# A change to a kernel

A Trainium2 kernel in Tile. Each change is traced through the code before it is run; then its result is given, and at the end why.

## The inputs

From the reference program:

~~~python
D_MODEL = 1024
BATCH = 1
SEQ = 512
DEPTH = 2
N_MIXERS = 2
N_GLA = (DEPTH + 1) // 2
N_NSA = DEPTH // 2
NORM_EPS = 1e-6
ROPE_THETA = 10000.0
NEG = -1e30
BIG = 1e9
GLA_HEADS = 4
GLA_DK = D_MODEL // 2 // GLA_HEADS
GLA_DV = D_MODEL // GLA_HEADS
GLA_QK = GLA_HEADS * GLA_DK
GLA_V = GLA_HEADS * GLA_DV
GLA_GATE_RANK = 16
GLA_GATE_NORMALIZER = 16.0
GLA_CHUNK = 64
GLA_IN = 2 * GLA_QK + GLA_V + GLA_GATE_RANK + GLA_V
NSA_HEADS = 16
NSA_GROUPS = 4
NSA_HPG = NSA_HEADS // NSA_GROUPS
NSA_DH = D_MODEL // NSA_HEADS
NSA_Q = NSA_HEADS * NSA_DH
NSA_KV = NSA_GROUPS * NSA_DH
CMP_BLOCK = 32
CMP_STRIDE = 16
CMP_HIDDEN = 256
SEL_BLOCK = 64
SEL_TOP = 16
WINDOW = 512
Q_BLOCK = 64
NSA_IN = NSA_Q + 6 * NSA_KV + 3 * NSA_HEADS + NSA_Q
DEPTH_2 = 1
N_HEADS = 16
HEAD_DIM = D_MODEL // N_HEADS
D_ATTN = N_HEADS * HEAD_DIM
BLOCK_Q = 128
SB_SCALE = HEAD_DIM ** -0.5
POOL_WINDOWS = (2, 4, 8, 16)
N_POOL_GROUPS = len(POOL_WINDOWS)
D_POOL = D_MODEL
IN_COLS = sum(SPLITS)
def setup_inputs(seed=0):
    out = dict(first_inputs(seed))
    for name, value in second_inputs(seed + 1).items():
        if name != "x":
            out[name + "_2"] = value
    return out
def setup_inputs(seed=0):
    import zlib
    import numpy as np
    out = dict(_drawn_inputs(seed))
    spreads = {}
    factors = {'gla_b_gk': 7.328,
     'nsa_b_gate': 8.0,
     'nsa_pe_k': 8.0,
     'nsa_pe_v': 2.81,
     'norm_gain_2': 8.0,
     'b_ada_2': 8.0,
     'pool_scale_2': 8.0}
    for name, (base, spread) in spreads.items():
        noise = np.random.default_rng([zlib.crc32(name.encode()), seed]).standard_normal(out[name].shape)
        drawn = base * np.exp(spread * noise) if base else spread * noise
        out[name] = __import__('jax').numpy.asarray(drawn.astype(out[name].dtype))
    for name, factor in factors.items():
        out[name] = (out[name] * factor).astype(out[name].dtype)
    return out
~~~

## The kernel

This version passes the check below. Parts that the changes do not touch are left out, as marked.

~~~python
import math
from contextlib import ExitStack
import numpy as np
import concourse.bass as bass
import concourse.tile as tile
from concourse import mybir
from concourse.masks import make_identity
from concourse._compat import with_exitstack
F32 = mybir.dt.float32
F32R = mybir.dt.float32r
BF16 = mybir.dt.bfloat16
I32 = mybir.dt.int32
AF = mybir.ActivationFunctionType
ALU = mybir.AluOpType
AX = mybir.AxisListType
P = 128
T = 512
D = 1024
KC = D // P
NB = T // P
EPS = 1e-6
NEG = -1e30
WINDOWS = (2, 4, 8, 16)
def nsa_steps(q_at, z_at):
    seq = [("q", 0), ("p", 0), ("cmp", 0)]
    for n in range(16):
        if n < 15:
            seq.append(("p", n + 1))
        seq.append(("pv", n))
        for g in range(4):
            if g < 3 and n == 4 * g + q_at:
                seq.append(("q", g + 1))
            if n == 4 * g + 3 and g < 3:
                seq.append(("cmp", g + 1))
            if n == min(4 * g + z_at, 15):
                seq.append(("z", g))
    return seq
SB_SLOTS = (
    ((0, 0), (("q", 1, 0), ("q", 1, 1))),
    ((0, 1), (("k", 1, 0), ("k", 1, 1))),
    ((1, 0), (("za", 0, 0), ("za", 0, 1), ("q", 2, 0))),
    ((1, 1), (("q", 2, 1), ("k", 2, 0), ("k", 2, 1))),
    ((2, 0), (("v", 2, 0), ("v", 2, 1), ("q", 3, 0))),
    ((2, 1), (("q", 3, 1), ("k", 3, 0), ("k", 3, 1))),
    ((3, 0), (("v", 3, 0), ("v", 3, 1), ("za", 1, 0))),
    ((3, 1), (("za", 1, 1), ("za", 2, 0), ("za", 2, 1))),
    (None, (("za", 3, 0), ("za", 3, 1))),
    (None, (("u", 0, 0), ("u", 0, 1))),
)
Z_FIRST = ((0, 0), (0, 1), (2, 1), (3, 0), (3, 1))
BANKS = {"pj": 2, "sc": 3, "tr": 2, "pv": 1}
BND = ((0, 2), (1, 3))
NSA_STEPS = nsa_steps(2, 7)
VEC = {}
_n = 0
for _name, _w in (("pre0", 8), ("post0", 8), ("pre1", 8), ("post1", 8), ("gain2", 8), ("pscale", 8),
# ... lines 57 to 59 left out
NVEC = _n
@with_exitstack
def tile_kernel(ctx, tc, xT, pos, vecs, w_gla, w_glr, w_gk, w_gla_out, w_nsa, w_tok, w_nsa_out, b_gate,
                pe_k, pe_v, ck1, cv1, ck2, cv2, cvec, w_ada, w_in2, pool_w, w_ba, w_bb, w_o2, out, dbg=None):
    nc = tc.nc
    V, S, G, TE = nc.vector, nc.scalar, nc.gpsimd, nc.tensor
    cp = ctx.enter_context(tc.tile_pool(name="consts", bufs=1))
    wp = ctx.enter_context(tc.tile_pool(name="weights", bufs=2))
    dp = ctx.enter_context(tc.tile_pool(name="dram", bufs=1, space=bass.MemoryType.DRAM))
    ps = ctx.enter_context(tc.tile_pool(name="psum", bufs=2, space=bass.MemoryType.PSUM))
    def f32(ap):
        return ap.bitcast(F32)
    def f32r(ap):
        return ap.bitcast(F32R)
    def dump(name, ap):
        if dbg is not None and name in dbg:
            nc.sync.dma_start(dbg[name], ap)
    S.preload_act_table_set("natural_log_exp_and_others")
    x = cp.tile([P, KC, T], F32, name="x")
    vec = cp.tile([P, NVEC], F32, name="vec")
    nc.sync.dma_start(vec, vecs)
    def load_x(c, t0):
        nc.sync.dma_start(x[:, c:c + 2, t0:t0 + 256], xT[:, c:c + 2, t0:t0 + 256])
    def vc(name, i=0):
        o = VEC[name][0] + i
        return vec[:, o:o + 1]
    ones = cp.tile([P, P], F32, name="ones")
    V.memset(ones, 1.0)
    ident = cp.tile([P, P], F32, name="ident")
    make_identity(nc, ident)
    ident_b = cp.tile([P, P], BF16, name="ident_b")
    V.tensor_copy(ident_b, ident)
    neg = cp.tile([P, P], BF16, name="neg")
    negs = cp.tile([P, P], BF16, name="negs")
# ... lines 94 to 97 left out
    hH = cp.tile([P, KC, T], F32R, name="hH")
    hL = cp.tile([P, KC, T], F32R, name="hL")
    mod = cp.tile([P, 24], F32, name="mod")
    norms = ctx.enter_context(ExitStack())
    npl = norms.enter_context(tc.tile_pool(name="norms", bufs=1, side="right"))
    def open_norms():
        nonlocal npl
        npl = norms.enter_context(tc.tile_pool(name="norms", bufs=1, side="right"))
    def load_unit(src, u, n=256, pool=None):
        hi = (pool or wp).tile([P, KC, n], F32R, tag="wh", name="w_hi")
        lo = (pool or wp).tile([P, KC, n], F32R, tag="wl", name="w_lo")
        h = n // 2
        for j in range(2):
            raw = wp.tile([P, KC, h], F32, tag="wr", name="w_raw", bufs=2)
            nc.sync.dma_start(raw, src[2 * u + j])
            s = slice(j * h, j * h + h)
            S.copy(hi[:, :, s], raw)
            V.tensor_sub(lo[:, :, s], raw, f32(hi[:, :, s]))
        return hi, lo
    ORDER = [(w_gla, u) for u in (8, 0, 2, 5, 6, 1, 3, 9, 10)]
    ORDER += [(w_gla_out, 0), (w_gla_out, 1), None, (w_tok, 0), (w_tok, 1)]
    ORDER += [(w_nsa, u) for u in (4, 7, 5, 6)]
    ORDER += [(w_nsa, st_[1] + (8 if st_[0] == "z" else 0)) for st_ in NSA_STEPS if st_[0] in ("q", "z")]
    ORDER += [(w_nsa_out, 0), (w_nsa_out, 1), None]
    ORDER += [(w_in2, 8), (w_in2, 9), None]
    base = {"q": 0, "k": 4, "v": 8, "za": 12, "u": 16}
    ORDER += [(w_in2, base[kd_] + g_) for _, prs_ in SB_SLOTS for kd_, g_, j_ in prs_ if j_ == 0]
    ORDER += [(w_in2, u) for u in (17, 20, 18, 21, 19, 22, 23)]
# ... lines 126 to 130 left out
    def prefetch(depth=1):
        while len(ahead) < depth and ORDER and ORDER[0]:
            o_ = ORDER.pop(0)
            ahead.append((o_, load_unit(*o_, n=280 if o_[0] is w_tok else 256)))
    def unit(src, u):
        prefetch()
        o_, t_ = ahead.pop(0)
        assert o_[0] is src and o_[1] == u
        prefetch()
        return t_
    def go_on():
        ORDER.pop(0)
        prefetch()
    def psum(tag):
        return ps.tile([P, 512], F32, tag=tag, name="ps_" + tag, bufs=BANKS[tag])
    def proj_feat(unit, j, p, aH, aL, m=P, t0=0, tn=T):
        wh, wl = unit
        s = slice(j * P, j * P + m)
        ts = slice(t0, t0 + tn)
        for k in range(KC):
            TE.matmul(p[:m, :tn], wh[:, k, s], aH[:, k, ts], start=(k == 0), stop=False)
            TE.matmul(p[:m, :tn], wh[:, k, s], aL[:, k, ts], start=False, stop=False)
            TE.matmul(p[:m, :tn], wl[:, k, s], aH[:, k, ts], start=False, stop=(k == KC - 1))
    def feat_pieces(unit, j, p, aH, aL):
        wh, wl = unit
        s = slice(j * P, j * P + P)
        for k in range(KC):
            TE.matmul(p, wh[:, k, s], aH[:, k], start=(k == 0), stop=False)
            TE.matmul(p, wh[:, k, s], aL[:, k], start=False, stop=False)
            TE.matmul(p, wl[:, k, s], aH[:, k], start=False, stop=(k == KC - 1))
            if k % 2:
                yield
    def tok_pieces(unit, tb, p, n, aH, aL):
        wh, wl = unit
        s = slice(tb * P, tb * P + P)
        for k in range(KC):
            TE.matmul(p[:, :n], aH[:, k, s], wh[:, k, :n], start=(k == 0), stop=False)
            TE.matmul(p[:, :n], aH[:, k, s], wl[:, k, :n], start=False, stop=False)
            TE.matmul(p[:, :n], aL[:, k, s], wh[:, k, :n], start=False, stop=(k == KC - 1))
            if k % 4 == 3:
                yield
    def proj_feats(jobs, aH, aL, t0, tn):
        ts = slice(t0, t0 + tn)
        for k in range(KC):
            for (wh, wl), j, p in jobs:
                s = slice(j * P, j * P + P)
                TE.matmul(p[:, :tn], wh[:, k, s], aH[:, k, ts], start=(k == 0), stop=False)
                TE.matmul(p[:, :tn], wh[:, k, s], aL[:, k, ts], start=False, stop=False)
                TE.matmul(p[:, :tn], wl[:, k, s], aH[:, k, ts], start=False, stop=(k == KC - 1))
    def proj_toks(jobs, aH, aL):
        for k in range(KC):
            for (wh, wl), tb, p, n in jobs:
                s = slice(tb * P, tb * P + P)
                TE.matmul(p[:, :n], aH[:, k, s], wh[:, k, :n], start=(k == 0), stop=False)
                TE.matmul(p[:, :n], aH[:, k, s], wl[:, k, :n], start=False, stop=False)
                TE.matmul(p[:, :n], aL[:, k, s], wh[:, k, :n], start=False, stop=(k == KC - 1))
    HALVES = (0, 256)
    def rsqrt(v, n):
        y = npl.tile([P, 4], F32, tag="rsy", name="rsy", bufs=2)[:, :n]
        t = npl.tile([P, 4], F32, tag="rst", name="rst", bufs=2)[:, :n]
        h = npl.tile([P, 4], F32, tag="rsh", name="rsh", bufs=2)[:, :n]
        V.tensor_scalar(t.bitcast(I32), v.bitcast(I32), 1, None, op0=ALU.logical_shift_right)
        V.tensor_scalar(y.bitcast(I32), t.bitcast(I32), -1, 0x5F3759DF, op0=ALU.mult, op1=ALU.add)
        V.tensor_scalar(h, v, -0.5, None, op0=ALU.mult)
        for _ in range(3):
            V.tensor_mul(t, y, y)
            V.tensor_mul(t, t, h)
            V.scalar_tensor_tensor(y, t, 1.5, y, op0=ALU.add, op1=ALU.mult)
        return y
    class Squares:
        def __init__(self, tag, pool_adds=()):
            self.tag = tag
            self.pool_adds = pool_adds
            self.acc = npl.tile([P, 256], F32, tag="acc" + tag, name="acc", bufs=2)
        def add(self, c, src, **kw):
            if c == 0:
                S.activation(self.acc, src, AF.Square, **kw)
                return
            q = npl.tile([P, 256], F32, tag="sq" + self.tag, name="sq", bufs=2)
            S.activation(q, src, AF.Square, **kw)
            (G if c in self.pool_adds else V).tensor_add(self.acc, self.acc, q)
        def rstd(self):
            p = psum("tr")
            for b in range(2):
                TE.matmul(p[:, b:b + 1], self.acc[:, b * P:(b + 1) * P], ones[:, 0:1], start=True, stop=True)
            v = npl.tile([P, 2], F32, tag="rsv", name="rsv", bufs=2)
            V.tensor_scalar(v, p[:, 0:2], 1.0 / D, EPS, op0=ALU.mult, op1=ALU.add)
            return rsqrt(v, 2)
    def spread(y):
        r = psum("tr")
        for b in range(2):
            d = npl.tile([P, P], F32, tag="rsd", name="rsd", bufs=2)
            V.tensor_scalar(d, ident, y[:, b:b + 1], None, op0=ALU.mult)
            TE.matmul(r[:, b * P:(b + 1) * P], ones, d, start=True, stop=True)
        return r[:, :256]
    def split_h(c, ts, tmp):
        S.copy(hH[:, c, ts], tmp)
        V.tensor_sub(hL[:, c, ts], tmp, f32(hH[:, c, ts]))
    def scaled_split(c, ts, gain):
        S.activation(hH[:, c, ts], x[:, c, ts], AF.Copy, scale=gain)
        V.scalar_tensor_tensor(hL[:, c, ts], x[:, c, ts], gain, f32(hH[:, c, ts]), op0=ALU.mult, op1=ALU.subtract)
    rc = cp.tile([P, NB], F32, name="rc")
    rT = cp.tile([P, T], F32, name="rT")
    def row_scales(t0, sq):
        y = sq.rstd()
        V.tensor_copy(rc[:, t0 // P:t0 // P + 2], y)
        S.copy(rT[:, t0:t0 + 256], spread(y))
    def reload(pool, src, c, ts):
        r = pool.tile([P, 2, 256], F32, tag="xr", name="xr", bufs=2)
        nc.sync.dma_start(r, src[:, c:c + 2, ts])
        return r
    def boundary(wsrc, gain, xsrc, gain2, mods=None, keep=None):
        for t0 in HALVES:
            for c in range(KC):
                split_h(c, slice(t0, t0 + 256), x[:, c, t0:t0 + 256])
        with tc.tile_pool(name="wout", bufs=2) as pool:
            us = [unit(wsrc, u) for u in range(2)] + [load_unit(wsrc, u, pool=pool) for u in (2, 3)]
            go_on()
            def out(t0, sq, m0):
                ts = slice(t0, t0 + 256)
                jobs = [(us[m // 2], m % 2, psum("sc") if m0 % 4 else psum("pj")) for m in range(m0, m0 + 2)]
                proj_feats(jobs, hH, hL, t0, 256)
                for m in range(m0, m0 + 2):
                    p = jobs[m - m0][2]
                    sq.add(m, p[:, :256])
                    S.activation(x[:, m, ts], p[:, :256], AF.Copy, scale=vc(gain, m))
            def post(t0, sq):
                ts = slice(t0, t0 + 256)
                r = spread(sq.rstd())
                sq = Squares("x")
                for c in range(KC):
                    if c % 2 == 0:
                        xo = reload(pool, xsrc, c, ts)
                    tmp = npl.tile([P, 256], F32, tag="ntmp", name="ptmp", bufs=2)
                    V.tensor_mul(tmp, x[:, c, ts], r)
                    (G if c % 2 else V).tensor_add(x[:, c, ts], xo[:, c % 2], tmp)
                    if mods is None:
                        scaled_split(c, ts, vc(gain2, c))
                    sq.add(c, x[:, c, ts])
                if keep is not None:
                    nc.sync.dma_start(keep[:, :, ts], x[:, :, ts])
                return sq
            def pre(t0, sq):
                if mods is None:
                    row_scales(t0, sq)
                    return
                ts = slice(t0, t0 + 256)
                r = spread(sq.rstd())
                for c in range(KC):
                    tmp = npl.tile([P, 256], F32, tag="ntmp", name="ntmp", bufs=2)
                    V.tensor_mul(tmp, x[:, c, ts], r)
                    S.activation(tmp, tmp, AF.Identity, scale=mods[0][:, c:c + 1], bias=mods[1][:, c:c + 1])
                    split_h(c, ts, tmp)
# ... lines 284 to 287 left out
            for i in range(4):
                if i == BND[mods is None][0]:
                    sqx = post(0, sqo)
                if i == BND[mods is None][1]:
                    pre(0, sqx)
                out(256, sqo2, 2 * i)
            sqx = post(256, sqo2)
        if mods is None:
            return lambda: pre(256, sqx)
        pre(256, sqx)
    OFF = [0, 128, 384, 768]
    BOTH = (((0,), (1,)), ((0,), (1,)), ((0, 1),), ((0, 1),))
    def turned(pool, ws, kb, es):
        n = T - kb * P
        pt = psum("tr")
        for j, e in enumerate(es):
            for qb in range(kb, NB):
                o = j * n + (qb - kb) * P
                TE.transpose(pt[:, o:o + P], ws[e][:, OFF[qb] + kb * P:OFF[qb] + (kb + 1) * P], ident)
        m = len(es) * n
        ph = pool.tile([P, T], F32R, tag="PTh", name="PTh", bufs=2)
        pl = pool.tile([P, T], F32R, tag="PTl", name="PTl", bufs=2)
        S.copy(ph[:, :m], pt[:, :m])
        V.tensor_sub(pl[:, :m], pt[:, :m], f32(ph[:, :m]))
        return [(e, (ph[:, j * n:(j + 1) * n], pl[:, j * n:(j + 1) * n])) for j, e in enumerate(es)]
    trig = ExitStack()
    tpl = trig.enter_context(tc.tile_pool(name="trig", bufs=1))
    cosT = tpl.tile([P, T], F32, name="cosT")
    sinT = tpl.tile([P, T], F32, name="sinT")
    def rope_tables(after):
        with tc.tile_pool(name="rope", bufs=1) as rp:
            pi_ = rp.tile([P, T], I32, name="pos_i")
            nc.sync.dma_start(pi_, pos.partition_broadcast(P))
            ang = rp.tile([P, T], F32, name="ang")
# ... lines 322 to 324 left out
            MAGIC = 12582912.0
# ... lines 326 to 329 left out
            LIM = 3.1415925
            for dst, quarter in ((sinT, 0.0), (cosT, 0.25)):
                kk = rp.tile([P, T], F32, tag="kk", name="kk")
# ... lines 333 to 335 left out
                rr = rp.tile([P, T], F32, tag="rr", name="rr")
# ... lines 337 to 345 left out
    amul = cp.tile([P, 8], F32, name="amul")
    def ada_steps(ap_, after):
        cb = ap_.tile([P, D], F32, name="cb")
# ... lines 349 to 351 left out
        for j in range(24):
            wt = ap_.tile([P, D], F32, tag="wada", name="wada", bufs=2)
# ... lines 354 to 365 left out
    with tc.tile_pool(name="gla", bufs=1) as gp:
        w_hi = wp.tile([P, KC, 272], F32R, tag="wh", name="w_hi")
        w_lo = wp.tile([P, KC, 272], F32R, tag="wl", name="w_lo")
        raws = [wp.tile([P, KC, 136], F32, tag="wr", name="w_raw", bufs=2) for _ in range(2)]
# ... lines 370 to 384 left out
        wgk = gp.tile([16, 512], F32, name="wgk")
        nc.sync.dma_start(wgk, w_gk)
        keep = gp.tile([P, 8, 64], F32, name="keep")
        G.memset(keep, 1.0)
        G.memset(keep[:, :, 0:1], 0.0)
        glrT = gp.tile([16, T], F32, name="glrT")
        GV = [gp.tile([P, NB, 256], F32, tag="gv", name="gv", bufs=2) for h in range(2)]
# ... lines 392 to 395 left out
        uz0 = load_unit(w_gla, 7, pool=early.enter_context(tc.tile_pool(name="gla_first", bufs=1)))
        prefetch()
        def gla_v(h, uv, gv, tbs, then=lambda: None):
# ... lines 399 to 402 left out
            for _, tb, pv, _ in jobs:
                V.tensor_scalar(gv[:, tb], pv[:, :256], rc[:, tb:tb + 1], None, op0=ALU.mult)
                if h == 0:
                    gl = gp.tile([P, 16], F32, tag="gl", name="gl", bufs=2)
# ... lines 407 to 420 left out
        AT = [gp.tile([P, P], F32, name="aT%d" % i) for i in range(2)]
        for t_ in AT:
            G.memset(t_[64:128, 0:64], 0.0)
        B = {}
        def gla_decay(h):
            pu = psum("sc")
            TE.matmul(pu, wgk[:, h * P:(h + 1) * P], glrT, start=True, stop=True)
            e1 = gp.tile([P, T], F32, tag="e1", name="e1", bufs=2)
# ... lines 429 to 431 left out
            ls = gp.tile([P, T], F32, tag="ls", name="ls", bufs=2)
            V.tensor_scalar(ls, pu, vc("bgk", h), 0.0, op0=ALU.add, op1=ALU.min)
            V.tensor_sub(ls, ls, e1)
            b = gp.tile([P, 8, 64], F32, tag="b", name="b", bufs=4)
# ... lines 436 to 439 left out
        ON = {}
        def gla_q(h, uq):
            b = B[h]
            ex = gp.tile([P, T], F32, tag="ex", name="ex", bufs=2)
# ... lines 444 to 447 left out
            qe = gp.tile([P, NB, 3, 64], F32, tag="qe", name="qe", bufs=2)
# ... lines 449 to 453 left out
            dec = gp.tile([P, NB, 2], F32, tag="dec", name="dec", bufs=2)
            S.activation(dec.rearrange("p a b -> p (a b)"), b[:, :, 63], AF.Exp, scale=1.0 / 16)
            V.tensor_mul(qe[:, :, 2], qe[:, :, 0], dec[:, :, 0:1].to_broadcast([P, NB, 64]))
            db = gp.tile([P, NB], F32, tag="db", name="db", bufs=2)
            V.tensor_mul(db, dec[:, :, 0], dec[:, :, 1])
            return qe, dec, db
        def gla_k(h, uk, dec):
            b = B[h]
            ex2 = gp.tile([P, T], F32, tag="ex", name="ex2", bufs=2)
            S.activation(ex2, b.rearrange("p c i -> p (c i)"), AF.Exp, scale=-1.0 / 16)
            G.tensor_mul(ex2, ex2, rT)
            ex3 = gp.tile([P, 8, 64], F32, tag="ex3", name="ex3", bufs=2)
# ... lines 466 to 471 left out
            kk = gp.tile([P, NB, 3, 64], F32, tag="kk", name="kk", bufs=2)
            kb = gp.tile([P, NB, 2, 64], F32, tag="kb", name="kb", bufs=2)
# ... lines 474 to 479 left out
        def gla_z(h, uz=None):
            uz = uz or unit(w_gla, 7 + h)
            for j in range(2):
                pz = psum("pj")
                proj_feat(uz, j, pz, hH, hL)
                V.tensor_mul(gz[:, 2 * h + j], pz, rT)
        def gla_core(h, gv):
            qe, dec, db = HQ[h]
            kk, kb = HK[h]
            St = gp.tile([P, 256], F32, tag="St", name="St", bufs=2)
            on = gp.tile([P, NB, 256], F32, tag="on", name="on", bufs=4)
            ss = gp.tile([P, NB], F32, tag="ss", name="ss", bufs=2)
            for a in range(NB):
# ... lines 493 to 505 left out
                scr = gp.tile([P, 256], F32, tag="scr", name="scr", bufs=2)
                S.activation(scr, po[:, :256], AF.Square, accum_out=ss[:, a:a + 1])
                V.tensor_copy(on[:, a], po[:, :256])
                if a < NB - 1:
                    pt = psum("tr")
                    TE.transpose(pt[:, :P], kb[:, a].rearrange("p b i -> p (b i)"), ident)
                    kt = gp.tile([P, P], F32, tag="kt", name="kt", bufs=2)
# ... lines 513 to 515 left out
                    Sn = gp.tile([P, 256], F32, tag="St", name="St", bufs=2)
# ... lines 517 to 526 left out
        def gla_gate(h):
            on = ON[h]
            zz = gz[:, 2 * h:2 * h + 2].rearrange("p a t -> p (a t)")
            S.activation(zz, zz, AF.Silu)
            for j in range(2):
                pt = psum("tr")
                for a in range(NB):
                    TE.transpose(pt[:, a * P:(a + 1) * P], on[:, a, j * P:(j + 1) * P], ident)
                c = 2 * h + j
                V.scalar_tensor_tensor(gz[:, c], pt, vc("hnorm", j), gz[:, c], op0=ALU.mult, op1=ALU.mult)
# ... lines 537 to 543 left out
        steps = ada_steps(adas.enter_context(tc.tile_pool(name="ada", bufs=1)), gz[:, 3, T - 1:T])
        def ada(n):
            for _ in range(n):
                next(steps, None)
        HQ, HK = {}, {}
        for g in range(2):
# ... lines 550 to 562 left out
            if g == 0:
                for h in (0, 1):
                    gla_gate(h)
                for h in (2, 3):
                    gv = gp.tile([P, NB, 256], F32, tag="gv", name="gv", bufs=2)
# ... lines 568 to 580 left out
    x1d = dp.tile([P, KC, T], F32, name="x1d")
    rest = boundary(w_gla_out, "post0", xT, "pre1", keep=x1d)
    dump("x1", x[:])
    with tc.tile_pool(name="nsa", bufs=1) as gp:
        bg = gp.tile([P, 48], F32, name="bg")
        nc.sync.dma_start(bg, b_gate.partition_broadcast(P))
        cmask = gp.tile([P, NB, 32], F32, name="cmask")
# ... lines 588 to 590 left out
        rv = gp.tile([P, 1], F32, name="rv")
        G.memset(rv, 1.0)
        G.affine_select(rv, rv, pattern=[[0, 1]], compare_op=ALU.is_ge, fill=0.0, base=-31, channel_multiplier=1)
        K2 = gp.tile([P, 4, 2, T], F32R, name="K2")
        kcm = gp.tile([P, 2, 4, P], F32, name="kcm")
        G.memset(kcm, 0.0)
        vv = gp.tile([P, NB, 2, 4, 2, 64], F32R, name="vv")
        vcm = gp.tile([P, 4, 4, 2, 64], F32R, name="vcm")
        G.memset(f32(vcm[:]), 0.0)
        gates = gp.tile([P, NB, 48], F32, name="gates")
# ... lines 601 to 622 left out
        def rope(p1, p2):
            r1 = gp.tile([P, T], F32, tag="r1", name="r1")
            r2 = gp.tile([P, T], F32, tag="r2", name="r2")
            tm = gp.tile([P, T], F32, tag="rtm", name="rtm", bufs=2)
            V.tensor_mul(r1, p1, cosT)
            tm2 = gp.tile([P, T], F32, tag="rtm", name="rtm2", bufs=2)
            V.tensor_mul(tm2, p1, sinT)
            V.tensor_mul(tm, p2, sinT)
            V.tensor_mul(r2, p2, cosT)
            V.tensor_sub(r1, r1, tm)
            V.tensor_add(r2, r2, tm2)
            return r1, r2
        def stack(r1, r2, i):
            t_ = gp.tile([64, T], F32, tag="stk", name="stk", bufs=2)
            for n, r in enumerate((r1, r2)):
                nc.sync.dma_start(t_[32 * n:32 * n + 32], r[32 * i:32 * i + 32])
            return t_
        def rope_unit(i):
            u = unit(w_nsa, i)
            p1 = psum("pj")
            proj_feat(u, 0, p1, hH, hL)
            p2 = psum("pj")
            proj_feat(u, 1, p2, hH, hL)
            return rope(p1, p2)
        with tc.tile_pool(name="cmp", bufs=1) as xp:
            def load_w1(src, m):
                t_ = xp.tile([P, 16, P], F32, tag="cw1", name="cw1", bufs=2)
                nc.sync.dma_start(t_, src[m])
                return t_
            w1k = [load_w1(ck1, m) for m in range(2)]
            STK = []
            for which, ped in enumerate((pe_k, pe_v)):
                st = xp.tile([P, 4, T], F32, tag="cst", name="cst", bufs=1)
# ... lines 656 to 667 left out
                pe = xp.tile([P, 16], F32, tag="pe", name="pe", bufs=2)
                nc.sync.dma_start(pe, ped)
                stp = xp.tile([P, 16, 4, 31], F32, tag="csp", name="csp", bufs=2)
# ... lines 671 to 675 left out
            def compress(which, w1s, w2d):
                stp = STK[which]
                hid = xp.tile([P, 2, 4, 32], F32, tag="hid", name="hid", bufs=2)
# ... lines 679 to 686 left out
                w2 = xp.tile([P, 2, 256 if which == 0 else 64], F32, tag="cw2%d" % which, name="cw2")
# ... lines 688 to 717 left out
        with tc.tile_pool(name="nsa_at", bufs=1) as tp:
            QS = {}
            QL = [tp.tile([P, T], F32R, name="Q2s%d" % i) for i in range(4)]
            for t_ in QL:
                G.memset(f32(t_[64:128]), 0.0)
            def nsa_q(g):
                r1, r2 = rope_unit(g)
                Q = []
# ... lines 726 to 728 left out
                sc = tp.tile([P, T], F32, tag="cmp", name="csc", bufs=3)
                S.copy(sc, pc)
                for i in range(4):
                    t_ = stack(r1, r2, i)
                    q = tp.tile([P, T], F32R, tag="Q2", name="Q2", bufs=4)
# ... lines 734 to 739 left out
            def nsa_cmp(g):
# ... lines 741 to 744 left out
                Pc = tp.tile([P, NB, 4, 32], F32, tag="cmp", name="Pc", bufs=3)
# ... lines 746 to 749 left out
                st1 = tp.tile([P, 16], F32, tag="st1", name="st1")
# ... lines 751 to 753 left out
                st2 = tp.tile([P, NB, 4], F32, tag="st2", name="st2")
# ... lines 755 to 764 left out
                PcH = tp.tile([P, T], F32R, tag="cmp", name="PcH", bufs=3)
                S.copy(PcH, pt2)
                PcL = tp.tile([P, T], F32R, tag="cmp", name="PcL", bufs=3)
                V.tensor_sub(PcL, pt2, f32(PcH[:]))
                return PcH, PcL
            def nsa_p(g, i):
                h = 4 * g + i
                q, qs = QS[g][0][i]
                pbs = [tp.tile([P, 1280], F32, tag="PB", name="PB", bufs=4) for _ in range(2)]
                sm = tp.tile([P, NB, 2], F32, tag="sm", name="sm", bufs=4)
                nmx = tp.tile([P, NB, 2], F32, tag="nmx", name="nmx", bufs=4)
                for qb in range(NB):
                    n = P * (qb + 1)
                    s = slice(qb * P, (qb + 1) * P)
                    if qb < 2:
                        p = psum("sc")
                        pp = p[:, :2 * n].rearrange("p (b n) -> p b n", b=2)
                        TE.matmul(pp, q[:, s], K2[:, g, :, 0:n], start=True, stop=False)
                        TE.matmul(pp, qs[:, s], K2[:, g, :, 0:n], start=False, stop=False)
                        TE.matmul(pp[:, :, n - P:n], ident_b, neg[:, None, :].to_broadcast([P, 2, P]),
                                  start=False, stop=True)
                        parts = [(pp[:, b], b) for b in range(2)]
                        V.tensor_reduce(nmx[:, qb], pp, axis=AX.X, op=ALU.max, negate=True)
                    else:
                        parts = []
                        for b in range(2):
                            p = psum("sc")
                            TE.matmul(p[:, :n], q[:, s], K2[:, g, b, 0:n], start=True, stop=False)
                            TE.matmul(p[:, :n], qs[:, s], K2[:, g, b, 0:n], start=False, stop=False)
                            TE.matmul(p[:, n - P:n], ident_b, neg, start=False, stop=True)
                            V.tensor_reduce(nmx[:, qb, b:b + 1], p[:, :n], axis=AX.X, op=ALU.max, negate=True)
                            parts.append((p[:, :n], b))
                    for pp_, b in parts:
                        S.activation(pbs[b][:, OFF[qb]:OFF[qb] + n], pp_, AF.Exp, bias=nmx[:, qb, b:b + 1],
# ... lines 799 to 801 left out
                for qb in range(NB):
                    for b in range(2):
                        o = slice(OFF[qb], OFF[qb] + P * (qb + 1))
                        G.tensor_scalar(pbs[b][:, o], pbs[b][:, o], sm[:, qb, b:b + 1], 0.0, op0=ALU.mult,
                                        op1=ALU.add)
                return pbs
            def nsa_pv(g, i, pbs, PcT):
                pv = psum("pv")
                for kb in range(NB):
                    for es in BOTH[kb]:
                        for b, pair in turned(tp, pbs, kb, es):
                            for p_ in pair:
                                first, last = (kb, b) == (0, 0) and p_ is pair[0], (kb, b) == (NB - 1, 1)
                                TE.matmul(pv[:, kb * P:], vv[:, kb, b, g].rearrange("p e d -> p (e d)"), p_,
                                          start=first, stop=last and p_ is pair[1])
                    if kb == 0:
                        for p_ in PcT:
                            TE.matmul(pv, vcm[:, g, i].rearrange("p e d -> p (e d)"), p_, start=False, stop=False)
                c = 2 * g + i // 2
                o = 64 * (i % 2)
                S.copy(x[o:o + 64, c], pv[64:128, :])
                V.tensor_add(x[o:o + 64, c], x[o:o + 64, c], pv[0:64, :])
            def nsa_z(g):
                u = unit(w_nsa, 8 + g)
                for j in range(2):
                    c = 2 * g + j
                    p = psum("pj")
                    proj_feat(u, j, p, hH, hL)
                    zz = tp.tile([P, T], F32, tag="cmp", name="zz", bufs=3)
                    V.tensor_mul(zz, p, rT)
                    S.activation(zz, zz, AF.Silu)
                    V.tensor_mul(x[:, c], x[:, c], zz)
            PB, PC = {}, {}
            for kind, n in NSA_STEPS:
# ... lines 836 to 841 left out
                elif kind == "p":
                    PB[n] = nsa_p(n // 4, n % 4)
                else:
                    nsa_pv(n // 4, n % 4, PB[n], PC[n // 4])
        dump("nsa_og", x[:])
    trig.close()
    open_norms()
    x2d = dp.tile([P, KC, T], F32, name="x2d")
# ... lines 850 to 852 left out
    with tc.tile_pool(name="sb_qk", bufs=1) as qp, tc.tile_pool(name="sb_v", bufs=2) as vp, ExitStack() as later:
        gp = None
        zero = vp.tile([P, 1], F32, name="zero", bufs=1)
        G.memset(zero, 0.0)
        TQ, TK, SV = {}, {}, {}
        QL = [qp.tile([P, T], F32R, name="SQs%d" % i) for i in range(6)]
        for t_ in QL:
            G.memset(f32(t_[64:128]), 0.0)
        def sb_split_v(g, tb, p):
            if g not in SV:
                SV[g] = vp.tile([P, NB, 4, 2, 64], F32R, tag="SV", name="SV", bufs=2)
            p = p[:, :256].rearrange("p (i d) -> p i d", i=4)
            S.copy(SV[g][:, tb, :, 0], p)
            V.tensor_sub(SV[g][:, tb, :, 1], p, f32(SV[g][:, tb, :, 0]))
        def sb_vs(uvs, t0):
            tbs = (t0 // P, t0 // P + 1)
            jobs = [(uvs[g], tb, psum("sc") if g else psum("pj"), 256) for g in range(2) for tb in tbs]
            for js in (jobs,) if t0 else (jobs[:2], jobs[2:]):
                proj_toks(js, hH, hL)
            for i, (_, tb, p, _) in enumerate(jobs):
                sb_split_v(i // 2, tb, p)
        def sb_q(g, j, p, t0=0, tn=T):
            ts = slice(t0, t0 + tn)
            for e in range(2):
                pe_ = p[64 * e:64 * e + 64, :tn]
                if t0 == 0:
                    TQ[g, 2 * j + e] = (qp.tile([P, T], F32R, tag="SQ", name="SQ", bufs=6),
                                        QL[(4 * g + 2 * j + e) % 6])
                q, qs = TQ[g, 2 * j + e]
                S.activation(q[0:64, ts], pe_, AF.Copy, scale=0.125)
                V.scalar_tensor_tensor(qs[0:64, ts], pe_, 0.125, f32(q[0:64, ts]), op0=ALU.mult, op1=ALU.subtract)
                S.copy(q[64:128, ts], f32(q[0:64, ts]))
        def sb_k(g, j, p, t0=0, tn=T):
            ts = slice(t0, t0 + tn)
            for e in range(2):
                pe_ = p[64 * e:64 * e + 64, :tn]
                if t0 == 0:
                    TK[g, 2 * j + e] = qp.tile([P, T], F32R, tag="SK", name="SK", bufs=6)
                k_ = TK[g, 2 * j + e]
                S.copy(k_[0:64, ts], pe_)
                V.tensor_sub(k_[64:128, ts], pe_, f32(k_[0:64, ts]))
        done = set()
        def sb_za(g, j, p):
            c = 2 * g + j
            zt = gp.tile([P, T], F32, tag="zt", name="zt", bufs=2)
            S.activation(zt, p, AF.Sigmoid)
            assert ((g, j) in done) == ((g, j) not in Z_FIRST)
            if (g, j) in done:
                V.tensor_mul(zt, p, zt)
                V.tensor_mul(x[:, c], x[:, c], zt)
            else:
                V.tensor_mul(x[:, c], p, zt)
            done.add((g, j, "z"))
        UNIT, UP = {}, []
        def sb_proj(kind, g, j):
            if j == 0:
                UNIT[kind] = unit(w_in2, base[kind] + g)
            if kind == "v":
                for tb in (2 * j, 2 * j + 1):
                    p = psum("pj")
                    yield from tok_pieces(UNIT[kind], tb, p, 256, hH, hL)
                    sb_split_v(g, tb, p)
                return
            p = psum("pj")
            for n_, _ in enumerate(feat_pieces(UNIT[kind], j, p, hH, hL)):
                if n_ < 3:
                    yield
            if kind == "u":
                UP.append(p)
            else:
                {"q": sb_q, "k": sb_k, "za": sb_za}[kind](g, j, p)
            yield
        W = {}
        def sb_w(g, pr):
            w = gp.tile([P, 2, 1280], F32, tag="SW", name="SW", bufs=2)
            W[g, pr] = w
            for qb in range(NB):
                n = P * (qb + 1)
                s = slice(qb * P, (qb + 1) * P)
                for es in ((0, 1),) if qb < 2 else ((0,), (1,)):
                    m = len(es)
                    p = psum("sc")[:, :m * n].rearrange("p (e n) -> p e n", e=m)
                    for j, e in enumerate(es):
                        (q, qs), k_ = TQ[g, 2 * pr + e], TK[g, 2 * pr + e]
                        TE.matmul(p[:, j], q[:, s], k_[:, 0:n], start=True, stop=False)
                        TE.matmul(p[:, j], qs[:, s], k_[:, 0:n], start=False, stop=False)
                        TE.matmul(p[:, j, n - P:n], ident_b, negs, start=False, stop=True)
                    sg = gp.tile([P, T], F32, tag="sg", name="sg",
                                 bufs=3)[:, :m * n].rearrange("p (e n) -> p e n", e=m)
                    be = gp.tile([P, T], F32, tag="be", name="be",
                                 bufs=2)[:, :m * n].rearrange("p (e n) -> p e n", e=m)
                    S.activation(be, p, AF.Sigmoid, scale=-1.0)
                    S.activation(sg, p, AF.Sigmoid)
                    sf = SF.pop(0)
                    SF.append(sf)
                    for j in range(m):
                        V.tensor_tensor_scan(sf[:, j, T - n:T][:, ::-1], be[:, j][:, ::-1],
                                             zero[:, 0:1].to_broadcast([P, n]), 1.0, ALU.mult, ALU.add)
                    G.tensor_mul(w[:, es[0]:es[-1] + 1, OFF[qb]:OFF[qb] + n], sg, sf[:, 0:m, T - n + 1:T + 1])
                    yield
        def sb_pv():
            last = None
            for g in range(4):
                for pr in range(2):
                    c = 2 * g + pr
                    dst = gp.tile([P, T], F32, tag="zt", name="ov", bufs=2) if (g, pr) in Z_FIRST else x[:, c]
                    for e in range(2):
                        pv = psum("pv")
                        for kb in range(NB):
                            with tc.high_priority(400):
                                (_, pair), = turned(gp, [W[g, pr][:, e_] for e_ in range(2)], kb, (e,))
                            yield
                            if last:
                                last()
                            yield
                            def last(g=g, pr=pr, c=c, dst=dst, e=e, kb=kb, pv=pv, pair=pair):
                                for p_ in pair:
                                    TE.matmul(pv[:, kb * P:], SV[g][:, kb, 2 * pr + e].rearrange("p e d -> p (e d)"),
                                              p_, start=(kb == 0 and p_ is pair[0]),
                                              stop=(kb == NB - 1 and p_ is pair[1]))
                                if kb < NB - 1:
                                    return
                                s = slice(64 * e, 64 * e + 64)
                                S.copy(dst[s], pv[64:128, :])
                                V.tensor_add(dst[s], dst[s], pv[0:64, :])
                                if e:
                                    done.add((g, pr))
                                    if (g, pr) in Z_FIRST:
                                        assert (g, pr, "z") in done
                                        G.tensor_mul(x[:, c], dst, x[:, c])
            yield
            last()
        uvs = [unit(w_in2, 8 + g) for g in range(2)]
        with tc.tile_pool(name="sb_first", bufs=2) as fp:
            uq, uk = load_unit(w_in2, 0, pool=fp), load_unit(w_in2, 4, pool=fp)
            go_on()
            for t0 in HALVES:
                sb_vs(uvs, t0)
                for u, to in ((uq, sb_q), (uk, sb_k)):
                    for j in range(2):
                        p = psum("pj")
                        proj_feat(u, j, p, hH, hL, t0=t0, tn=256)
                        to(0, j, p, t0, 256)
        gp = later.enter_context(tc.tile_pool(name="sb", bufs=1))
        SF = [gp.tile([P, 2, T + 1], F32, name="SF%d" % i) for i in range(2)]
        for sf in SF:
            G.memset(sf[:, :, T:T + 1], 1.0)
        pvs = sb_pv()
        with tc.manual_schedule(engines={mybir.EngineType.PE}):
            for n, (pair, prs) in enumerate(SB_SLOTS):
                scores = sb_w(*pair) if pair else iter(())
                projs = (None for pr_ in prs for _ in sb_proj(*pr_))
                if n == 2:
                    next(pvs)
                for i in range(8):
                    if n > 1 and (n, i) != (2, 0):
                        next(pvs, None)
                    next(scores, None)
                    for _ in range(4 * len(prs) * (i + 1) // 8 - 4 * len(prs) * i // 8):
                        next(projs)
                    if n > 1:
                        next(pvs, None)
                for _ in projs:
                    pass
            for _ in pvs:
                pass
        dump("sb_og", x[:])
    with tc.tile_pool(name="br", bufs=1) as gp:
        pH = gp.tile([P, KC, T], F32R, name="pH")
        pL = gp.tile([P, KC, T], F32R, name="pL")
        aH = gp.tile([P, KC, T], F32R, name="aH")
        aL = gp.tile([P, KC, T], F32R, name="aL")
        icnt = gp.tile([P, 16], F32, name="icnt")
        G.iota(icnt, pattern=[[1, 16]], base=1, channel_multiplier=0, allow_small_or_imprecise_dtypes=True)
        V.reciprocal(icnt, icnt)
        DD, PW = {}, {}
        def pool_diff(g, ready=None):
            win = WINDOWS[g]
            uu = None if ready else unit(w_in2, 16 + g)
            pw = gp.tile([P, 2, 256], F32, tag="zt", name="pw", bufs=4)
            nc.sync.dma_start(pw, pool_w[:, g])
            dH = gp.tile([P, 2, T], F32R, tag="dH", name="dH", bufs=2)
            dL = gp.tile([P, 2, T], F32R, tag="dL", name="dL", bufs=2)
            for j in range(2):
                p = ready[j] if ready else psum("pj")
                if not ready:
                    proj_feat(uu, j, p, hH, hL)
                u0 = gp.tile([P, T], F32, tag="zt", name="u0", bufs=4)
# ... lines 1041 to 1043 left out
                while sh < win:
                    nx = gp.tile([P, T], F32, tag="us", name="us", bufs=3)
# ... lines 1046 to 1049 left out
                d = gp.tile([P, T], F32, tag="us", name="ud", bufs=3)
# ... lines 1051 to 1053 left out
                V.tensor_sub(d[:, :win], d[:, :win], u0[:, :win])
                S.copy(dH[:, j], d)
                V.tensor_sub(dL[:, j], d, f32(dH[:, j]))
            pwh = gp.tile([P, 2, 256], F32R, tag="pwh", name="pwh")
            pwl = gp.tile([P, 2, 256], F32R, tag="pwl", name="pwl")
            S.copy(pwh, pw)
            V.tensor_sub(pwl, pw, f32(pwh[:]))
            DD[g] = dH, dL, pwh, pwl
        def pool_out(g):
            dH, dL, pwh, pwl = DD[g]
            uz = unit(w_in2, 20 + g)
            for j in range(2):
# ... lines 1066 to 1068 left out
                zt = gp.tile([P, T], F32, tag="zt", name="zt", bufs=4)
                S.activation(zt, p, AF.Sigmoid)
                V.tensor_mul(zt, p, zt)
                pm = psum("sc")
                js = slice(j * P, (j + 1) * P)
                for k in range(2):
                    TE.matmul(pm, pwh[:, k, js], dH[:, k], start=(k == 0), stop=False)
                    TE.matmul(pm, pwh[:, k, js], dL[:, k], start=False, stop=False)
                    TE.matmul(pm, pwl[:, k, js], dH[:, k], start=False, stop=(k == 1))
                V.scalar_tensor_tensor(zt, pm, vc("pscale", c), zt, op0=ALU.mult, op1=ALU.mult)
                S.copy(pH[:, c], zt)
                V.tensor_sub(pL[:, c], zt, f32(pH[:, c]))
        for g in range(4):
            pool_diff(g, None if g else UP)
            if g:
                pool_out(g - 1)
        pool_out(3)
        for c in range(KC):
            S.copy(aH[:, c], x[:, c])
            V.tensor_sub(aL[:, c], x[:, c], f32(aH[:, c]))
        def merge(src_m, src_w, oH, oL, add):
            for i in range(4):
                um = unit(w_in2, src_m + i)
                sgs = []
                for j in range(2):
                    p = psum("pj")
                    proj_feat(um, j, p, hH, hL)
                    sg = gp.tile([P, T], F32, tag="zt", name="sgm", bufs=4)
                    S.activation(sg, p, AF.Sigmoid)
                    sgs.append(sg)
                uw = unit(src_w, i)
                for j in range(2):
# ... lines 1101 to 1103 left out
                    if add:
                        V.tensor_mul(sg, p2, sg)
                        V.tensor_add(x[:, m], x[:, m], sg)
                    else:
                        V.tensor_mul(x[:, m], p2, sg)
        merge(28, w_bb, pH, pL, False)
        merge(24, w_ba, aH, aL, True)
    for t0 in HALVES:
        for c in range(KC):
            split_h(c, slice(t0, t0 + 256), x[:, c, t0:t0 + 256])
    open_norms()
    with tc.tile_pool(name="wout", bufs=2) as pool:
        us = [unit(w_o2, u) for u in range(2)] + [load_unit(w_o2, u, pool=pool) for u in (2, 3)]
        for t0 in HALVES:
            ts = slice(t0, t0 + 256)
            sq = Squares("o")
            for m in range(KC):
# ... lines 1121 to 1132 left out
def _units(w, n=P):
    w = np.asarray(w)
    k, m = w.shape
    return np.ascontiguousarray(w.reshape(k // P, P, m // n, n).transpose(2, 1, 0, 3))
def _fm(v):
    return np.asarray(v).reshape(-1, P).T
def layout(inp):
    f = {k: np.asarray(v) for k, v in inp.items()}
    a = {}
    a["xT"] = np.ascontiguousarray(f["x"][0].T.reshape(KC, P, T).transpose(1, 0, 2))
    a["pos"] = np.ascontiguousarray(f["positions"][0].astype(np.int32, copy=False))
    inv = np.float32(10000.0) ** (-np.arange(0, 64, 2, dtype=np.float32) / np.float32(64))
    parts = {"pre0": f["pre_norm"][0], "post0": f["post_norm"][0], "pre1": f["pre_norm"][1],
             "post1": f["post_norm"][1], "gain2": f["norm_gain_2"][0], "pscale": f["pool_scale_2"][0],
             "fgain": f["final_gain_2"], "bada": f["b_ada_2"][0], "bgk": f["gla_b_gk"][0],
             "hnorm": f["gla_head_norm"][0], "inv": np.tile(inv, 4)}
# ... lines 1149 to 1155 left out
    def rot(cols):
        c = cols.reshape(D, 4, 2, 32).transpose(0, 2, 1, 3)
        return c.reshape(D, 256)
# ... lines 1159 to 1182 left out
ARGS = ["xT", "pos", "vecs", "w_gla", "w_glr", "w_gk", "w_gla_out", "w_nsa", "w_tok", "w_nsa_out", "b_gate",
        "pe_k", "pe_v", "ck1", "cv1", "ck2", "cv2", "cvec", "w_ada", "w_in2", "pool_w", "w_ba", "w_bb", "w_o2"]
def kernel(**inputs):
# ... lines 1186 to 1190 left out
    for name in ARGS:
        arrays[f"in_{name}_dram"] = a[name]
        args.append(nc.dram_tensor(f"in_{name}_dram", a[name].shape, mybir.dt.from_np(a[name].dtype),
                                   kind="ExternalInput").ap())
    args.append(nc.dram_tensor("out_0_dram", (P, KC, T), F32, kind="ExternalOutput").ap())
    with tile.TileContext(nc) as tc:
        tile_kernel(tc, *args)
    r = run_bass_kernel_spmd(nc, [arrays], core_ids=[0])
# ... lines 1199 to 1201 left out
~~~

## The check

Each version is built for the chip and then run in the instruction-level simulator with its race detector on. The run must end, and the outputs must be finite and agree with the reference within bounds. A version can fail by a data race, a semaphore race, a deadlock, NaN or inf, wrong values, a read of memory that it has not written, or a refusal by the build. The simulator fills memory that was never written with NaN and refuses most reads of bytes that still belong to an earlier tile. Tile gives a tile its slot at its first write; tiles of one tag take their slots in the order in which the code first writes them, while other ready work may be reordered; a deadlock over slots is found when the kernel is built.

## Change 1, to the kernel above

~~~diff
--- before.py
+++ after.py
@@ -103,6 +103,8 @@
     def open_norms():
         nonlocal npl
         npl = norms.enter_context(tc.tile_pool(name="norms", bufs=1, side="right"))
+    splits = None
+    step = 0
     def load_unit(src, u, n=256, pool=None):
         hi = (pool or wp).tile([P, KC, n], F32R, tag="wh", name="w_hi")
         lo = (pool or wp).tile([P, KC, n], F32R, tag="wl", name="w_lo")
@@ -110,10 +112,19 @@
         for j in range(2):
             raw = wp.tile([P, KC, h], F32, tag="wr", name="w_raw", bufs=2)
             nc.sync.dma_start(raw, src[2 * u + j])
-            s = slice(j * h, j * h + h)
-            S.copy(hi[:, :, s], raw)
-            V.tensor_sub(lo[:, :, s], raw, f32(hi[:, :, s]))
+            def split(s=slice(j * h, j * h + h), raw=raw):
+                S.copy(hi[:, :, s], raw)
+                V.tensor_sub(lo[:, :, s], raw, f32(hi[:, :, s]))
+            if splits is None:
+                split()
+            else:
+                splits.append((step + 2 + j, split))
         return hi, lo
+    def run_splits(all_=False):
+        while splits and (all_ or splits[0][0] <= step):
+            splits.pop(0)[1]()
+            if not all_:
+                return
     ORDER = [(w_gla, u) for u in (8, 0, 2, 5, 6, 1, 3, 9, 10)]
     ORDER += [(w_gla_out, 0), (w_gla_out, 1), None, (w_tok, 0), (w_tok, 1)]
     ORDER += [(w_nsa, u) for u in (4, 7, 5, 6)]
@@ -134,6 +145,7 @@
             ahead.append((o_, load_unit(*o_, n=280 if o_[0] is w_tok else 256)))
     def unit(src, u):
         prefetch()
+        run_splits(True)
         o_, t_ = ahead.pop(0)
         assert o_[0] is src and o_[1] == u
         prefetch()
@@ -959,8 +971,7 @@
                     for e in range(2):
                         pv = psum("pv")
                         for kb in range(NB):
-                            with tc.high_priority(400):
-                                (_, pair), = turned(gp, [W[g, pr][:, e_] for e_ in range(2)], kb, (e,))
+                            (_, pair), = turned(gp, [W[g, pr][:, e_] for e_ in range(2)], kb, (e,))
                             yield
                             if last:
                                 last()
@@ -998,13 +1009,17 @@
         for sf in SF:
             G.memset(sf[:, :, T:T + 1], 1.0)
         pvs = sb_pv()
-        with tc.manual_schedule(engines={mybir.EngineType.PE}):
+        E = mybir.EngineType
+        splits = []
+        with tc.manual_schedule(engines={E.PE, E.DVE, E.Activation, E.Pool}):
             for n, (pair, prs) in enumerate(SB_SLOTS):
                 scores = sb_w(*pair) if pair else iter(())
                 projs = (None for pr_ in prs for _ in sb_proj(*pr_))
                 if n == 2:
                     next(pvs)
                 for i in range(8):
+                    step += 1
+                    run_splits()
                     if n > 1 and (n, i) != (2, 0):
                         next(pvs, None)
                     next(scores, None)
@@ -1016,6 +1031,8 @@
                     pass
             for _ in pvs:
                 pass
+            run_splits(True)
+        splits = None
         dump("sb_og", x[:])
     with tc.tile_pool(name="br", bufs=1) as gp:
         pH = gp.tile([P, KC, T], F32R, name="pH")
~~~

### Trace

1. The diff, hunk by hunk.
 - `splits = None`, `step = 0`: two names in `tile_kernel`.
 - `load_unit`: the copy and subtraction into `hi`/`lo` (tags wh, wl, reading wr) become a closure, run at once or queued at `step + 2 + j`.
 - `run_splits`: runs one due closure, or all of them.
 - `unit`: gains `run_splits(True)` before the pop.
 - `sb_pv`: `tc.high_priority(400)` around `turned` (tags PTh, PTl, PSUM tag tr) is removed.
 - The slot loop: `manual_schedule` covers PE, DVE, Activation and Pool instead of PE alone; `step` is counted; due splits are run.
 - After the loop: `run_splits(True)`, then `splits = None`.

2. Scoping. Could `load_unit` miss the new `splits` list? `splits` and `step` are assigned only in the body of `tile_kernel`, and the inner functions only read them or append to or pop from the list, so the closure cells give the current values. `raw` and `s` are bound as defaults; `hi` and `lo` are fresh per call. `E` is bound before its use. The names work.

3. Split before use. Could a unit be read before its closure runs? Inside the block, `unit` runs every queued closure before `ahead.pop(0)`, and the queue holds at most that unit's two closures, because `prefetch` keeps one unit ahead. The first unit, q1, is loaded by `go_on()` while `splits` is None and is split at once. The unit loaded during the last `unit` call, 17, is split by the closing `run_splits(True)`. The bytes are written before the first read under the same name.

4. Slots of wh, wl and wr (two each). The unit after next takes the slot of a unit whose projections have all been issued, since `projs` runs its jobs one after another. The two raws of one load are both consumed before the next load, at the forced run at the latest. No wait here points forward in program order.

5. Tag zt (two slots). Does `ov` plus the za tiles overrun? In slot 7, `ov` for (2,1) lives from about i=4, while za20 and za21 each write and drop one tile in turn. The product for (2,1) itself needs za21's x, so the passing kernel also needed za21 to use the slot that `ov` does not hold. Program order serves that: one slot is held and the other turns over.

6. Tags SQ and SK (six slots). q(1,1) writes its tiles at i=7 of slot 0, after the six score steps of (0,0) ending at i=5 have read tiles 1 and 2. q(2,0) at i=7 of slot 2 replaces those of (0,1), read in slot 1. The later ones have the same spacing. These waits point backward.

7. Tag SW, `bufs=2`. W(0,0) is filled in slot 0, W(0,1) in slot 1, W(1,0) in slot 2. The third needs the first one's slot. When is W(0,0) last read? `sb_pv` starts at `if n == 2: next(pvs)` with `turned` for e=0, kb=0. At i=0 the first `next(pvs)` is skipped and the second only passes a yield. From i=1 on, each i does one `turned` and one `last()`: i=1 gives (0,kb1), i=2 (0,kb2), i=3 (0,kb3), i=4 (1,kb0), and i=7 (1,kb3). So W(0,0) is read until i=7 of slot 2.
 The first write of W(1,0) is `G.tensor_mul(w[...], sg, sf...)`, traced at i=0 of slot 2. A tile's release depends on all its accessors, so this Pool instruction cannot start until the i=7 transposes are done. The question is whether the other engines reach i=7 without it.

8. What the blocked multiply holds. It reads `sg` (three slots) and `sf`, one of only two SF tiles taken in turn by `SF.pop(0)`. Slot 2 has six score units, one per i from 0 to 5. Unit 0 uses one SF tile and unit 1 the other; unit 2, at i=2, returns to unit 0's tile. Its `V.tensor_tensor_scan` overwrites what the blocked multiply has still to read, so it waits for that multiply. Likewise the fourth `S.activation(sg, ...)`, at i=3, needs the sg slot held by unit 0.

9. Effect with DVE and Activation in written order. DVE at i=2 does the `turned` subtraction for kb2, then stops at the scan. Behind it stands the `V.tensor_sub(pl...)` of kb3, at i=3. On PE, kb3's transposes can go into a tr bank, but at i=4 `last()` for kb3 reads its `pl`, which is never written. VectorE's and ScalarE's queues are strict FIFO by the Trainium skill's PSUM page, so nothing behind the scan passes it once that order is issued. PE, also in manual order, stops at that matmul; the transposes of i=5 to i=7 lie behind it.
 The ring is: Pool multiply (unit 0 of W(1,0)) waits for W(0,0)'s last transpose; that stands behind PE's kb3 matmul; that waits for DVE's `pl`; that stands behind the scan of unit 2; that waits for the Pool multiply.

10. Does the old form avoid this ring? There only PE was fixed. Activation and DVE could take the `turned` copies and subtractions ahead of the waiting scan and sg activation, and `high_priority(400)` favoured exactly those. PE's six score tiles of slot 2 fit too: the first three sc banks are drained by be/sg, and the next three tiles refill them with no further sg needed. So PE could reach i=7 and free W(0,0). Both the freedom and the priority are gone after the change.

11. Does a partial release rescue it? W is one tile `[P, 2, 1280]`; `turned` at i=7 reads `W[g, pr][:, 1]`, in the same tile. The release covers the whole tile, so no half is handed on early. Could the deferred splits break the ring? They only add instructions on ACT and DVE.

12. Weighing. The weight splits, zt, SQ and SK order backward and raise no fault. The SW/SF cycle is met in slot 2 on every schedule that keeps the written order on DVE, Pool and PE; no race or wrong value comes before it. What remains uncertain is how strictly `manual_schedule` keeps the order, which the Trainium skill does not say. The forecast is a deadlock over slots, most likely found at build.

Verdict before the run: it deadlocks (chance of passing: 6 in 100).

### Result

The version deadlocked.

~~~text
DeadlockException: Deadlock detected!
Tile SW_7972 (needed by I-7986, InstTensorTensor from kernel.py::963) is waiting for a slot of tag 'SW' (without tag= or offset=, a tile's tag is its name) of pool 'sb' (bufs=2); all of that tag's slots are held by SW_7675, SW_7820.
Tile w_raw_8160 (needed by I-8161, InstDMACopy from kernel.py::114) is waiting for a slot of tag 'wr' of pool 'weights' (bufs=2); all of that tag's slots are held by w_raw_7991, w_raw_8158.
Tile sg_8078 (needed by I-8081, InstActivation from kernel.py::957) is waiting for a slot of tag 'sg' (without tag= or offset=, a tile's tag is its name) of pool 'sb' (bufs=3); all of that tag's slots are held by sg_7980, sg_8015, sg_8049.
If the tiles on a line above must be live at the same time, raise bufs= for their tag or give some of them another tag.
  line 1213, in kernel: with tile.TileContext(nc) as tc:
~~~

## Trying a fix

Steps 7 to 9 found this ring: SW_7972 is W(1,0), held off by SW_7675, W(0,0). sg_8078, the fourth sigmoid tile, fits step 8; w_raw_8160 queues behind w_raw_7991, whose split stands behind the blocked scan. The transposes must finish one slot earlier.

~~~diff
--- before.py
+++ after.py
@@ -48,5 +48,5 @@
     (None, (("u", 0, 0), ("u", 0, 1))),
 )
-Z_FIRST = ((0, 0), (0, 1), (2, 1), (3, 0), (3, 1))
+Z_FIRST = ((0, 1), (3, 1))
 BANKS = {"pj": 2, "sc": 3, "tr": 2, "pv": 1}
 BND = ((0, 2), (1, 3))
@@ -1016,15 +1016,15 @@
                 scores = sb_w(*pair) if pair else iter(())
                 projs = (None for pr_ in prs for _ in sb_proj(*pr_))
-                if n == 2:
+                if n == 1:
                     next(pvs)
                 for i in range(8):
                     step += 1
                     run_splits()
-                    if n > 1 and (n, i) != (2, 0):
+                    if n > 0 and (n, i) != (1, 0):
                         next(pvs, None)
                     next(scores, None)
                     for _ in range(4 * len(prs) * (i + 1) // 8 - 4 * len(prs) * i // 8):
                         next(projs)
-                    if n > 1:
+                    if n > 0:
                         next(pvs, None)
                 for _ in projs:
~~~

Slot n now transposes W of slot n-1, so W(0,0) is last read at i=7 of slot 1, before W(1,0) is written; two SW tiles suffice. The outputs of (0,0), (2,1) and (3,0) now finish before their za projections, hence the shorter Z_FIRST. SV, zt, SQ and SK reuse still points backward, and no space is added. A fault hidden behind the first deadlock, or an unprinted order inside manual scheduling, remains the risk. Chance of passing: 85 in 100.

The patched version passed the check.

The pass confirms that the earlier start removes the ring with DVE, Activation and Pool still in written order; nothing ran on a chip. The patch cures the fault. It gives up `sb_pv`'s overlap with slot 9, except for one last step. "must finish one slot earlier" is too strong: a later first write would serve too. "finish before their za projections" is false: (0,0) and (3,0) finish after those begin. No hunk was tested alone.

## Why change 1 failed

With `bufs=2`, while both slots are held, a third tile's first write waits for all accessors of one of the two tiles; for `SW` here that is the first tile. That release rule is Tile's. Once the engines issue in written order, those accessors must come earlier in that order, or depend on nothing that the blocked write holds.

In the kernel before the change only PE was fixed. DVE and Activation could pass the waiting scan, and `tc.high_priority(400)` favoured the `turned` work that frees the tile. The patched start puts the last read of each `SW` tile before the first write of its successor.

On a chip. The build stops while the instructions are being ordered, so no program exists and nothing reaches a chip.

The trace in hindsight. The verdict was right. Steps 7 to 9 decided it, and their counts hold.

Step 6 is false in "The later ones have the same spacing": k(2,0) and k(3,0) replace tiles last read two slots earlier, q(2,1) one. Its conclusion stands.

Step 3 is false in "is split by the closing `run_splits(True)`": unit 17 is loaded at i=0 of slot 9, so its splits fall due at i=2 and i=3 and the loop's own `run_splits()` would run them. Its conclusion, that the bytes are written before the first read, stands.

The doubt in step 12, how strictly `manual_schedule` keeps the order, is settled for this build: it was strict enough to deadlock. Step 10's account of the old schedule rests on reasoning about free reordering; the passing kernel agrees with it. Step 12 named no second fault, and the patched version showed none.

To carry over. When more engines are put under a fixed issue order, check for each tag whether the last use of the tile a new one replaces comes before the new one's first write in the written order. Where it does not, follow what that blocked write holds up: the order is a deadlock if the last use is among it.
